# A change to a kernel

A Trainium2 kernel in raw Bass. Each change is traced through the code before it is run; then its result is given, and at the end why.

## The inputs

From the reference program:

~~~python
D_MODEL = 1024
BATCH = 1
SEQ = 256
DEPTH = 2
DEC_BATCH = 1
DEC_SEQ = 1024
PAST_LEN = 256
GRID_W = 64
HEAD_DIM = 64
A_HEADS = 8
A_KV_HEADS = 2
A_GROUP = A_HEADS // A_KV_HEADS
A_WIDTH = A_HEADS * HEAD_DIM
B_HEADS = 4
B_QK_DIM = 32
B_V_DIM = 64
B_WIDTH = B_HEADS * B_V_DIM
C_HEADS = 4
C_DK = 32
C_DV = 64
C_WIDTH = C_HEADS * C_DV
GATE_RANK = 16
GLA_TAU = 16.0
CHUNK = 64
D_MIX = A_WIDTH + B_WIDTH + C_WIDTH
Q_BLOCK = 128
ROPE_THETA = 10000.0
EPS = 1e-6
IN_SIZES = (A_WIDTH, A_KV_HEADS * HEAD_DIM, A_KV_HEADS * HEAD_DIM,
            B_HEADS * 2 * B_QK_DIM, B_HEADS * 2 * B_QK_DIM, B_WIDTH,
            C_HEADS * C_DK, C_HEADS * C_DK, C_WIDTH, 2 * GATE_RANK, D_MIX)
IN_WIDTH = sum(IN_SIZES)
kernel_name = 'hybrid_diffusion_parallel_heads_step'
~~~

The reference program's inputs, by name, type and shape:

~~~text
x_prompt: float32 [1, 256, 1024]
x_sample: float32 [1, 1024, 1024]
c: float32 [1, 1024]
cache_a_k: float32 [1, 2, 2, 256, 64]
cache_a_v: float32 [1, 2, 2, 256, 64]
cache_b_k: float32 [1, 2, 4, 256, 64]
cache_b_v: float32 [1, 2, 4, 256, 64]
state_c_fwd: float32 [1, 2, 4, 32, 64]
state_c_bwd: float32 [1, 2, 4, 32, 64]
c_ctx: float32 [1024]
w_mod: float32 [2, 1024, 3072]
b_mod: float32 [2, 3072]
g_pre: float32 [2, 1024]
g_post: float32 [2, 1024]
w_in: float32 [2, 1024, 3104]
w_out: float32 [2, 1024, 1024]
a_q_gain: float32 [2, 64]
a_k_gain: float32 [2, 64]
b_lambda_q1: float32 [2, 32]
b_lambda_k1: float32 [2, 32]
b_lambda_q2: float32 [2, 32]
b_lambda_k2: float32 [2, 32]
b_out_gain: float32 [2, 64]
c_gate_w_fwd: float32 [2, 16, 128]
c_gate_b_fwd: float32 [2, 128]
c_gate_w_bwd: float32 [2, 16, 128]
c_gate_b_bwd: float32 [2, 128]
c_out_gain: float32 [2, 64]
~~~

## The kernel

This version passes the check below. Parts that the changes do not touch are left out, as marked.

~~~python
from contextlib import ExitStack
import concourse.bass as bass
from concourse import mybir
F32 = mybir.dt.float32
F32R = mybir.dt.float32r
ACT = mybir.ActivationFunctionType
ALU = mybir.AluOpType
AX_X = mybir.AxisListType.X
P = 128
D_MODEL = 1024
DEPTH = 2
SEQ, DEC_SEQ, PAST = 256, 1024, 256
GRID_W = 64
HEAD_DIM = 64
A_HEADS, A_KV = 8, 2
B_HEADS, B_QK, B_V = 4, 32, 64
C_HEADS, C_DK, C_DV = 4, 32, 64
RANK, TAU = 16, 16.0
EPS = 1e-6
ROPE_THETA = 10000.0
KD = D_MODEL // P
TS = DEC_SEQ // P
TP = SEQ // P
T = TS + TP
TOK = T * P
NB = 512
Z_COLS = 3 * NB
C_COL0 = Z_COLS
LR_COL0 = C_COL0 + NB
U_COL0 = LR_COL0 + 2 * RANK
IN_WIDTH = U_COL0 + D_MODEL
BLOCKS = [("z", 2 * NB, NB), ("z", 0, NB), ("z", NB, NB), ("c", C_COL0, NB), ("lr", LR_COL0, P),
          ("u", U_COL0, NB), ("u", U_COL0 + NB, NB)]
Z_BLOCKS = 3
RING = 12
STAGES = 3
def tile_rows(t):
    return slice(t * P, (t + 1) * P)
class Chain:
    def __init__(self, eng, sem):
        self.eng, self.sem, self.n = eng, sem, 0
    def __call__(self, ins):
        self.n += 1
        ins.then_inc(self.sem, 1)
        self.eng.wait_ge(self.sem, self.n)
class ProjectionFront:
    def __init__(self, nc, ctx, l, io, per, s):
        self.l, self.io, self.per, self.s = l, io, per, s
        self.stage = ctx.enter_context(nc.sbuf_tensor("w_stage", [P, STAGES, NB], F32))
        self.xs = ctx.enter_context(nc.sbuf_tensor("x_tiles", [P, 2, D_MODEL], F32))
        self.xn = ctx.enter_context(nc.sbuf_tensor("x_normed", [P, D_MODEL], F32))
        self.ss = ctx.enter_context(nc.sbuf_tensor("x_stats", [P, 3, T], F32))
        self.tp = [ctx.enter_context(nc.psum_tensor(f"h_tr{i}", [P, KD, P], F32)) for i in range(2)]
    def load_x(self, sp, t):
        s, io = self.s, self.io
        if t >= 2:
            sp.wait_ge(s["p_xn"], t - 1)
        new, old, r = ((io["y_sample"], io["x_sample"], t * P) if t < TS
                       else (io["y_prompt"], io["x_prompt"], (t - TS) * P))
        with sp.If(self.l < 1):
            sp.dma_start(self.xs[:, t % 2, :], old[r:r + P, :]).then_inc(s[f"p_x{t % 2}"], 16)
        with sp.Else():
            sp.dma_start(self.xs[:, t % 2, :], new[r:r + P, :]).then_inc(s[f"p_x{t % 2}"], 16)
    def load_w(self, sp, first, end):
        s = self.s
        for n in range(first, min(end, KD * len(BLOCKS))):
            (_, c0, cols), k = BLOCKS[n // KD], n % KD
            if n >= STAGES:
                sp.wait_ge(s["p_wlo"], n - STAGES + 1)
            sp.dma_start(self.stage[:, n % STAGES, 0:cols],
                         self.io["w_in"][bass.ds(self.l, 1), k * P:(k + 1) * P, c0:c0 + cols].rearrange("a p n -> (a p) n")
                         ).then_inc(s[f"p_w{n % STAGES}"], 16)
    def square(self, act, t):
        s, ss = self.s, self.ss
        act.wait_ge(s[f"p_x{t % 2}"], 16 * (t // 2 + 1))
        if t:
            act.wait_ge(s["p_turned"], t)
        act.activation(self.xn[:, :], self.xs[:, t % 2, :], ACT.Square, accum_out=ss[:, 0, t:t + 1]).then_inc(s["p_sq"], 1)
        act.wait_ge(s["p_sq"], t + 1)
        act.activation(ss[:, 1, t:t + 1], ss[:, 0, t:t + 1], ACT.Sqrt, bias=self.per["eps"][:, :],
                       scale=1.0 / D_MODEL).then_inc(s["p_std"], 1)
    def norm_x(self, dve, t):
        s, ss = self.s, self.ss
        dve.wait_ge(s["p_std"], t + 1)
        dve.reciprocal(ss[:, 2, t:t + 1], ss[:, 1, t:t + 1]).then_inc(s["p_rstd"], 1)
        dve.wait_ge(s["p_rstd"], t + 1)
        dve.tensor_scalar(self.xn[:, :], self.xs[:, t % 2, :], ss[:, 2, t:t + 1], None, ALU.mult).then_inc(s["p_xn"], 1)
    def turn(self, pe, t):
        s = self.s
        pe.wait_ge(s["p_xn"], t + 1)
        if t >= 2:
            pe.wait_ge(s["p_h32"], t - 1)
        for k in range(KD):
            mm = pe.transpose(self.tp[t % 2][:, k, :], self.xn[:, k * P:(k + 1) * P], self.per["ident"][:, :])
        mm.then_inc(s["p_turned"], 1)
def modulation_block(nc, l, io, per, f, s):
    NT = 3 * KD
    WST, KH = 4, KD // 2
    CH = 3 * D_MODEL // NB
    MB = NB // P
    with ExitStack() as ctx:
        def sb(name, shape, dt=F32):
            return ctx.enter_context(nc.sbuf_tensor(name, shape, dt))
# ... lines 104 to 116 left out
        acc = [ctx.enter_context(nc.psum_tensor(f"mod_acc{i}", [P, NB], F32)) for i in range(2)]
        tr = ctx.enter_context(nc.psum_tensor("mod_tr", [P, NB], F32))
        col = ctx.enter_context(nc.psum_tensor("mod_col", [P, NT, 4], F32))
        block = ctx.enter_context(nc.Block())
        def layer(ap):
            return ap[bass.ds(l, 1)]
        @block.sync
        def _(sp):
            def load_w(i):
                c, k0 = i // 2, (i % 2) * KH
                if i >= WST:
                    sp.wait_ge(s["m_lo"], i - WST + 1)
                src = io["w_mod"][bass.ds(l, 1), k0 * P:(k0 + KH) * P, c * NB:(c + 1) * NB]
                sp.dma_start(wst[:, i % WST, :, :], src.rearrange("a (k p) n -> p (a k) n", p=P)).then_inc(s[f"m_w{i % WST}"], 16)
            for i in range(WST):
                load_w(i)
            sp.dma_start(rows[0:NT, :], layer(io["b_mod"]).rearrange("a (m p) -> (a m) p", p=P)).then_inc(s["m_small"], 16)
            sp.dma_start(rows[NT:NT + KD, :], layer(io["g_pre"]).rearrange("a (m p) -> (a m) p", p=P)).then_inc(s["m_small"], 16)
# ... lines 135 to 140 left out
            C = C_HEADS * C_DK
# ... lines 142 to 146 left out
            for i in range(WST, 2 * CH):
                load_w(i)
            f.load_x(sp, 0)
            f.load_x(sp, 1)
            f.load_w(sp, 0, STAGES)
        @block.tensor
        def _(pe):
            def turn(c):
                pe.wait_ge(s["m_evac"], c + 1)
                for m in range(MB):
                    mm = pe.transpose(col[:, c * MB + m, :], parts[:, c, m * P:(m + 1) * P], per["ident"][0:4, 0:4])
                mm.then_inc(s["m_turned"], 1)
            pe.wait_ge(s["m_cond"], 2)
            for i in range(2 * CH):
                c = i // 2
                pe.wait_ge(s["m_lo"], i + 1)
                if i % 2 == 0 and c >= 2:
                    pe.wait_ge(s["m_evac"], c - 1)
                for kk in range(KH):
                    for q, w in enumerate((w_hi, w_lo)):
                        mm = pe.matmul(acc[c % 2][:, :], cond[:, (i % 2) * KH + kk, :], w[:, i % 2, kk, :],
                                       start=(i % 2 == 0 and kk == 0 and q == 0), stop=(i % 2 == 1 and kk == KH - 1 and q == 1))
                mm.then_inc(s["m_used"], 1)
                if i % 2 and c:
                    turn(c - 1)
            f.turn(pe, 0)
# ... lines 173 to 176 left out
        def _(act):
            def hi(i):
                act.wait_ge(s[f"m_w{i % WST}"], 16 * (i // WST + 1))
                if i >= 2:
                    act.wait_ge(s["m_used"], i - 1)
                act.copy(w_hi[:, i % 2, :, :], wst[:, i % WST, :, :]).then_inc(s["m_hi"], 1)
            hi(0)
            hi(1)
            for c in range(CH):
# ... lines 186 to 189 left out
                act.wait_ge(s["m_used"], 2 * c + 2)
                act.copy(parts[:, c, :], acc[c % 2][0:4, :]).then_inc(s["m_evac"], 1)
                if c + 1 < CH:
                    hi(2 * c + 3)
# ... lines 194 to 225 left out
def projection_block(nc, l, io, per, f, s):
    with ExitStack() as ctx:
        def sb(name, shape, dt=F32):
            return ctx.enter_context(nc.sbuf_tensor(name, shape, dt))
# ... lines 230 to 234 left out
        h32 = sb("h32", [P, KD, P])
        zt = sb("z_raw", [P, 3, NB])
        zo = sb("z_out", [P, 3, NB])
        tm = sb("z_tmp", [P, 3, NB])
        hst = sb("head_stats", [P, 2, 3, A_HEADS])
        zp = [ctx.enter_context(nc.psum_tensor(f"z_acc{i}", [P, NB], F32)) for i in range(4)]
        block = ctx.enter_context(nc.Block())
        Zs, Us = io["Zs"], io["Us"]
        NW = KD * len(BLOCKS)
        def group(t):
            return 0 if t < TS else 1
        uses = []
        for b, (kind, _, _) in enumerate(BLOCKS):
            if kind in ("z", "u"):
                uses += [(b, kind, t) for t in range(T)]
            elif kind == "c":
                uses += [(b, f"cT{m}", tb) for m in range(2) for tb in range(3)] + [(b, "cv", t) for t in range(T)]
            else:
                uses += [(b, "lr", tb) for tb in range(3)]
        first_use = {b: min(i for i, u in enumerate(uses) if u[0] == b) for b in range(len(BLOCKS))}
        last_use = {b: max(i for i, u in enumerate(uses) if u[0] == b) for b in range(len(BLOCKS))}
        U_USE0 = first_use[len(BLOCKS) - 2]
        def new_stores(slot, i):
            return sum(2 for j in range(slot, i, 3) if j % T >= TS and BLOCKS[j // T][1] > 0)
        def tok_block(tb):
            return slice(tb * NB, min((tb + 1) * NB, TOK))
        def free_ring(eng, n):
            b, k = divmod(n - RING, KD)
            if k < KD - 1:
                eng.wait_ge(s["p_wfree"], b * (KD - 1) + k + 1)
            else:
                eng.wait_ge(s["p_acc"], last_use[b] + 1)
        @block.sync
        def _(sp):
            def store_z(b, t):
                i = b * T + t
                sp.wait_ge(s["p_zo"], i + 1)
                c0 = BLOCKS[b][1]
                sp.dma_start(Zs[tile_rows(t), c0:c0 + NB], zo[:, i % 3, :]).then_inc(s[f"p_out{i % 3}"], 16)
                if t >= TS:
                    rows = slice((t - TS) * P, (t - TS + 1) * P)
                    outs = {0: (), NB: (("new_a_k", 0, A_KV), ("new_a_v", A_KV * HEAD_DIM, A_KV)),
                            2 * NB: (("new_b_k", 0, B_HEADS), ("new_b_v", B_HEADS * B_V, B_HEADS))}[c0]
                    for name, c, heads in outs:
                        dst = io[name][bass.ds(l, 1), :, rows, :].rearrange("a h t d -> t (a h) d")
                        sp.dma_start(dst, zo[:, i % 3, c:c + heads * HEAD_DIM].rearrange("t (h d) -> t h d", h=heads)
                                     ).then_inc(s[f"p_new{i % 3}"], 16)
            def store_u(b, t):
                j = (b - len(BLOCKS) + 2) * T + t
                i = Z_BLOCKS * T + j
                sp.wait_ge(s["p_ev"], U_USE0 + j + 1)
                c0 = BLOCKS[b][1] - U_COL0
                sp.dma_start(Us[tile_rows(t), c0:c0 + NB], zo[:, i % 3, :]).then_inc(s[f"p_out{i % 3}"], 16)
            ahead = 4 + STAGES
            f.load_x(sp, 2)
            f.load_w(sp, STAGES, KD)
            f.load_x(sp, 3)
            for b, (kind, _, _) in enumerate(BLOCKS):
                f.load_w(sp, (b + 1) * KD, (b + 1) * KD + ahead)
                for t in range(T):
                    if b == 0 and t + 4 < T:
                        f.load_x(sp, t + 4)
                    if t == T - 2:
                        f.load_w(sp, (b + 1) * KD + ahead, (b + 2) * KD)
                    if kind == "z":
                        store_z(b, t)
                    elif kind == "u":
                        store_u(b, t)
            n = Z_BLOCKS * T + 2 * T
            for i in range(3):
                sp.wait_ge(s[f"p_out{i}"], 16 * len(range(i, n, 3)))
                sp.wait_ge(s[f"p_new{i}"], 16 * new_stores(i, Z_BLOCKS * T))
        @block.tensor
        def _(pe):
            def product(i, acc, lhs, rhs, b, w_first):
                if i >= 4:
                    pe.wait_ge(s["p_ev"], i - 3)
                last = i == last_use[b]
                for k in range(KD):
                    n = b * KD + k
                    slot = n % RING
                    if i == first_use[b]:
                        pe.wait_ge(s["p_wlo"], n + 1)
                    parts = ((h_hi, w_hi), (h_hi, w_lo), (h_lo, w_hi))
                    for q, (hh, ww) in enumerate(parts):
                        w_ap, h_ap = ww[:, slot, rhs if not w_first else lhs], hh[:, k, lhs if not w_first else rhs]
                        mm = pe.matmul(acc, w_ap if w_first else h_ap, h_ap if w_first else w_ap,
                                       start=(k == 0 and q == 0), stop=(k == KD - 1 and q == 2))
                        if last and q == 2 and k < KD - 1:
                            mm.then_inc(s["p_wfree"], 1)
                if last:
# ... lines 326 to 329 left out
            for i, (b, what, j) in enumerate(uses):
                acc = zp[i % 4]
                if b == 0:
                    pe.wait_ge(s["p_h"], j + 1)
                if what in ("z", "u"):
                    product(i, acc[:, :], tile_rows(j), slice(0, NB), b, False)
                elif what == "cv":
                    product(i, acc[:, 0:2 * P], tile_rows(j), slice(2 * P, 4 * P), b, False)
                else:
                    m = 0 if what == "lr" else int(what[2])
                    tb = tok_block(j)
                    product(i, acc[:, 0:tb.stop - tb.start], slice(m * P, (m + 1) * P), tb, b, True)
                if b == 0 and j + 2 < T:
                    f.turn(pe, j + 2)
        @block.scalar
        def _(act):
            def hi_h(t):
                act.wait_ge(s["p_h32"], t + 1)
                act.copy(h_hi[:, :, tile_rows(t)], h32[:, :, :]).then_inc(s["p_hhi"], 1)
            def hi_w(n):
                cols = BLOCKS[n // KD][2]
                act.wait_ge(s[f"p_w{n % STAGES}"], 16 * (n // STAGES + 1))
                if n >= RING:
                    free_ring(act, n)
                act.copy(w_hi[:, n % RING, 0:cols], stage[:, n % STAGES, 0:cols]).then_inc(s["p_whi"], 1)
            def evacuate(i):
                b, what, j = uses[i]
                act.wait_ge(s["p_acc"], i + 1)
                acc = zp[i % 4]
                if what == "z":
                    if i >= 3:
                        act.wait_ge(s["p_zo"], i - 2)
                    act.copy(zt[:, i % 3, :], acc[:, :]).then_inc(s["p_ev"], 1)
                elif what == "u":
                    q = Z_BLOCKS * T + i - U_USE0
                    act.wait_ge(s[f"p_out{q % 3}"], 16 * len(range(q % 3, q, 3)))
                    act.activation(zo[:, q % 3, :], acc[:, :], ACT.Silu).then_inc(s["p_ev"], 1)
                elif what == "cv":
                    act.copy(per["cv"][:, j, :], acc[:, 0:2 * P]).then_inc(s["p_ev"], 1)
                else:
                    tb = tok_block(j)
                    rows = 2 * RANK if what == "lr" else P
                    dst = per["lrT"] if what == "lr" else per["cqT"] if what == "cT0" else per["ckT"]
                    act.copy(dst[0:rows, tb], acc[0:rows, 0:tb.stop - tb.start]).then_inc(s["p_ev"], 1)
            def head_std(i):
                if BLOCKS[i // T][1] > NB:
                    return
                heads = A_HEADS if BLOCKS[i // T][1] == 0 else A_KV
                n = i - T + 1
                act.wait_ge(s["p_hss"], n)
                act.activation(hst[:, i % 2, 1, 0:heads], hst[:, i % 2, 0, 0:heads], ACT.Sqrt, bias=per["eps"][:, :],
                               scale=1.0 / HEAD_DIM).then_inc(s["p_hstd"], 1)
            for n in range(STAGES):
                hi_w(n)
            hi_h(0)
            hi_w(3)
            hi_w(4)
            hi_h(1)
            f.square(act, 2)
            for n in range(5, KD):
                hi_w(n)
            for i, (b, what, j) in enumerate(uses):
                if i == last_use[b] and b + 1 < len(BLOCKS):
                    for k in range(4, KD):
                        hi_w((b + 1) * KD + k)
                evacuate(i)
                if 0 < i <= Z_BLOCKS * T:
                    head_std(i - 1)
                if b == 0 and j + 2 < T:
                    hi_h(j + 2)
                    if j + 3 < T:
                        f.square(act, j + 3)
                if i == first_use[b] and b + 1 < len(BLOCKS):
                    for k in range(4):
                        hi_w((b + 1) * KD + k)
        @block.gpsimd
        def _(pool):
            for n in range(NW):
                cols = BLOCKS[n // KD][2]
                pool.wait_ge(s["p_whi"], n + 1)
                pool.tensor_tensor(w_lo[:, n % RING, 0:cols], stage[:, n % STAGES, 0:cols],
                                   w_hi[:, n % RING, 0:cols].bitcast(F32), ALU.subtract).then_inc(s["p_wlo"], 1)
        @block.vector
        def _(dve):
            do = Chain(dve, s["p_dve"])
            def affine(t):
                g = group(t)
                dve.wait_ge(s["p_turned"], t + 1)
                if t:
                    dve.wait_ge(s["p_h"], t)
                for k in range(KD):
                    ins = dve.tensor_scalar(h32[:, k, :], tp[t % 2][:, k, :], per["h_scale"][:, g, k:k + 1],
                                            per["h_shift"][:, g, k:k + 1], ALU.mult, ALU.add)
                ins.then_inc(s["p_h32"], 1)
            def lo_h(t):
                dve.wait_ge(s["p_hhi"], t + 1)
                dve.tensor_tensor(h_lo[:, :, tile_rows(t)], h32[:, :, :], h_hi[:, :, tile_rows(t)].bitcast(F32),
                                  ALU.subtract).then_inc(s["p_h"], 1)
            def heads_view(ap, heads):
                return ap.rearrange("p (h d) -> p h d", h=heads)
            def rope(dst, src, t, heads, half, cos, sin, tmp):
                d = heads_view(dst, heads)
                x = heads_view(src, heads)
                w = dst.shape[1] // heads
                c = cos[:, t, :].unsqueeze(1).broadcast_to([P, heads, w])
                do(dve.tensor_tensor(d, x, c, ALU.mult))
                x4 = src.rearrange("p (h g e f) -> p h g e f", h=heads, e=2, f=half)
                t4 = tmp.rearrange("p (h g e f) -> p h g e f", h=heads, e=2, f=half)
                s3 = sin[:, t, :].rearrange("p (g e f) -> p g e f", e=2, f=half)
                g = w // (2 * half)
                for e in range(2):
                    sn = s3[:, :, e, :].unsqueeze(1).broadcast_to([P, heads, g, half])
                    do(dve.tensor_tensor(t4[:, :, :, e, :], x4[:, :, :, 1 - e, :], sn, ALU.mult))
                return dve.tensor_tensor(dst, dst, tmp, ALU.add)
            def head_sums(i):
                c0 = BLOCKS[i // T][1]
                if c0 > NB:
                    return
                heads = A_HEADS if c0 == 0 else A_KV
                dve.wait_ge(s["p_ev"], i + 1)
                w = heads * HEAD_DIM
                do(dve.tensor_tensor(tm[:, 0, 0:w], zt[:, i % 3, 0:w], zt[:, i % 3, 0:w], ALU.mult))
                dve.tensor_reduce(hst[:, i % 2, 0, 0:heads], heads_view(tm[:, 0, 0:w], heads), AX_X,
                                  ALU.add).then_inc(s["p_hss"], 1)
            def finish_tile(i):
                b, t = divmod(i, T)
                c0 = BLOCKS[b][1]
                z, o = zt[:, i % 3, :], zo[:, i % 3, :]
                dve.wait_ge(s["p_ev"], i + 1)
                if i >= 3:
                    dve.wait_ge(s[f"p_out{i % 3}"], 16 * (i // 3))
                    if new_stores(i % 3, i):
                        dve.wait_ge(s[f"p_new{i % 3}"], 16 * new_stores(i % 3, i))
                if c0 <= NB:
                    heads = A_HEADS if c0 == 0 else A_KV
                    w = heads * HEAD_DIM
                    dve.wait_ge(s["p_hstd"], i - T + 1)
                    do(dve.reciprocal(hst[:, i % 2, 2, 0:heads], hst[:, i % 2, 1, 0:heads]))
                    zv = heads_view(z[:, 0:w], heads)
                    do(dve.tensor_tensor(heads_view(tm[:, 1, 0:w], heads), zv,
                                         hst[:, i % 2, 2, 0:heads].unsqueeze(2).broadcast_to([P, heads, HEAD_DIM]), ALU.mult))
                    gain = per["gains"][:, 0 if c0 == 0 else 1, :].unsqueeze(1).broadcast_to([P, heads, HEAD_DIM])
                    if t < TS:
                        do(dve.tensor_tensor(heads_view(tm[:, 2, 0:w], heads), heads_view(tm[:, 1, 0:w], heads), gain, ALU.mult))
                        last = rope(o[:, 0:w], tm[:, 2, 0:w], t, heads, 16, per["cosA"], per["sinA"], tm[:, 1, 0:w])
                    else:
                        last = dve.tensor_tensor(heads_view(o[:, 0:w], heads), heads_view(tm[:, 1, 0:w], heads), gain, ALU.mult)
                    if c0 == NB:
                        do(last)
                        do(dve.tensor_copy(o[:, P:2 * P], z[:, P:2 * P]))
                        if t < TS:
                            last = rope(o[:, 2 * P:NB], z[:, 2 * P:NB], t, 2 * B_HEADS, 8, per["cosB"], per["sinB"], tm[:, 1, 0:2 * P])
                        else:
                            last = dve.tensor_copy(o[:, 2 * P:NB], z[:, 2 * P:NB])
                else:
                    do(dve.tensor_copy(o[:, 2 * P:NB], z[:, 2 * P:NB]))
                    if t < TS:
                        last = rope(o[:, 0:2 * P], z[:, 0:2 * P], t, 2 * B_HEADS, 8, per["cosB"], per["sinB"], tm[:, 1, 0:2 * P])
                    else:
                        last = dve.tensor_copy(o[:, 0:2 * P], z[:, 0:2 * P])
                last.then_inc(s["p_zo"], 1)
# ... lines 491 to 495 left out
            for i, (b, what, j) in enumerate(uses):
                if b == 0 and j + 2 < T:
                    affine(j + 2)
                    lo_h(j + 2)
# ... lines 500 to 505 left out
CHUNK = 64
NC_S, NC_P = DEC_SEQ // CHUNK, SEQ // CHUNK
S_SLOTS = NC_S + 1 + NC_P + 1
def gla_block(nc, l, io, per, mid, att, s):
    CD, CV = C_HEADS * C_DK, C_HEADS * C_DV
    with ExitStack() as ctx:
        def sb(name, shape, dt=F32):
            return ctx.enter_context(nc.sbuf_tensor(name, shape, dt))
        def ps(name):
            return ctx.enter_context(nc.psum_tensor(name, [P, NB], F32))
# ... lines 516 to 533 left out
        def slot0(t):
            return 0 if t < TS else NC_S + 1
        def step_of(d, t, c):
            n = 2 * (t if t < TS else t - TS) + c
            chunks = NC_S if t < TS else NC_P
            return n if d == 0 else chunks - 1 - n
# ... lines 540 to 568 left out
            def running_sums(t):
                if t >= 2:
                    pe.wait_ge(s["g_exp"], t - 1)
                for d in range(2):
                    mm = pe.matmul(cum_ps[t % 2][:, d * P:(d + 1) * P], gate[:, t, d * CD:(d + 1) * CD], per["tri"][:, d, :],
                                   start=True, stop=True)
                mm.then_inc(s["g_cum"], 1)
# ... lines 576 to 624 left out
            def blockdiag(t):
                b = t % 2
                pool.wait_ge(s["g_qt"], t + 1)
                if t >= 2:
                    pool.wait_ge(s["g_at"], 2 * t - 2)
                for d in range(2):
                    ins = pool.tensor_tensor(qbd[:, b, d, :, :], qt[:, t, d, :].unsqueeze(1).broadcast_to([P, C_HEADS, P]),
                                             per["bdmask"][:, :].unsqueeze(2).broadcast_to([P, C_HEADS, P]), ALU.mult)
                ins.then_inc(s["g_qbd"], 1)
# ... lines 634 to 694 left out
            def both(ap):
                return ap.unsqueeze(1).broadcast_to([P, 2, P])
            def scale_qk(t):
                b = t % 2
                dve.wait_ge(s["g_exp"], t + 1)
                if t >= 2:
                    dve.wait_ge(s["g_at"], 2 * t - 2)
                q, k = both(per["cqT"][:, tile_rows(t)]), both(per["ckT"][:, tile_rows(t)])
                dve.scalar_tensor_tensor(out=qt[:, t, :, :], in0=q, scalar=float(C_DK) ** -0.5, in1=ex[:, b, 0, :, :],
                                         op0=ALU.mult, op1=ALU.mult).then_inc(s["g_qt"], 1)
                dve.tensor_tensor(kt[:, b, 0, :, :], k, ex[:, b, 1, :, :], ALU.mult)
                dve.tensor_tensor(kt[:, b, 1, :, :], k, ex[:, b, 2, :, :], ALU.mult).then_inc(s["g_mul"], 1)
            def advance(d, t, c):
                n = slot0(t) + step_of(d, t, c)
                do(dve.scalar_tensor_tensor(out=st[:, d, n + 1, :], in0=st[:, d, n, :], scalar=el[:, t, d, c:c + 1],
                                            in1=st[:, d, n + 1, :], op0=ALU.mult, op1=ALU.add))
# ... lines 711 to 734 left out
            def join(n):
                t = backward[n]
                dve.wait_ge(s["g_inter"], n + 1)
                dve.tensor_tensor(oc[:, t, :], cum_ps[n % 2][:, 0:CV], oi[:, t, :], ALU.add).then_inc(s["g_oc"], 1)
# ... lines 739 to 748 left out
KT = (PAST + DEC_SEQ + SEQ) // P
KT_S = (PAST + DEC_SEQ) // P
KEYS = KT * P
ATT_STEPS = KT_S + 1
PREP = 30
PREP_AT = (3, 3, 4, 4, 4, 3, 3, 3, 3, 0, 0)
PREP_Q, PREP_MAX, PREP_LAST = 3, 6, 27
HALF = 5
QK_W = {"A": HEAD_DIM, "B": B_QK}
SPLIT_CHAIN = {"A": 4, "B": 5}
def attention_front(nc, ctx):
    def sb(name, shape, dt=F32):
        return ctx.enter_context(nc.sbuf_tensor(name, shape, dt))
    return {
        "kraw": {u: sb(f"k_raw{u}", [P, KT, QK_W[u]]) for u in "AB"},
        "qraw": {u: sb(f"q_raw{u}", [P, T, QK_W[u]]) for u in "AB"},
        "v": {u: sb(f"v{u}", [P, KT, HEAD_DIM + 1]) for u in "AB"},
        "kst": {u: sb(f"k_stack{u}", [P, KT, P], F32R) for u in "AB"},
        "qst": {u: sb(f"q_stack{u}", [P, T, P], F32R) for u in "AB"},
        "qst2": sb("q_stackA2", [P, T, P], F32R)}
def load_part(sp, s, l, io, u, dst, h, what, sem):
    w = HEAD_DIM if what == "v" else QK_W[u]
    if u == "A":
        kv = h // (A_HEADS // A_KV)
        c = {"q": h * HEAD_DIM, "k": A_HEADS * HEAD_DIM + kv * HEAD_DIM,
             "v": (A_HEADS + A_KV) * HEAD_DIM + kv * HEAD_DIM}[what]
    else:
        base, nb = (A_HEADS + 2 * A_KV) * HEAD_DIM, B_HEADS * 2 * B_QK
        c = {"q": base + h * B_QK, "k": base + nb + h * B_QK, "v": base + 2 * nb + (h // 2) * B_V}[what]
    src = io["Zs"][:, bass.ds(c, w)].rearrange("(t p) d -> p t d", p=P)
    first = 0 if what == "q" else PAST // P
    sp.dma_start(dst[:, first:, 0:w], src).then_inc(s[sem], 16)
    if what != "q":
        cache = io[f"cache_{u.lower()}_{what}"]
        head = h // (A_HEADS // A_KV) if u == "A" else h // 2
        c0 = (h % 2) * B_QK if (u == "B" and what == "k") else 0
        src = cache[bass.ds(l, 1), bass.ds(head, 1), :, bass.ds(c0, w)].rearrange("a b (t p) d -> p (a b t) d", p=P)
        sp.dma_start(dst[:, 0:first, 0:w], src).then_inc(s[sem], 16)
def load_qk(sp, s, l, io, att, u, h):
    load_part(sp, s, l, io, u, att["kraw"][u], h, "k", f"a_raw{u}")
    load_part(sp, s, l, io, u, att["qraw"][u], h, "q", f"a_raw{u}")
def load_v(sp, s, l, io, att, u, h):
    load_part(sp, s, l, io, u, att["v"][u], h, "v", f"a_v{u}")
def split(pool, s, per, att, u, h, chain0):
    n = [0]
    def do(ins):
        n[0] += 1
        ins.then_inc(s["a_pool"], 1)
        pool.wait_ge(s["a_pool"], chain0 + n[0])
    def copy(dst, src):
        one = per["one"][:, :].unsqueeze(2).broadcast_to(list(src.shape))
        return pool.tensor_tensor(dst, src, one, ALU.mult)
# ... lines 801 to 815 left out
def attention_block(nc, l, io, per, mid, att, s):
    A, B = "A", "B"
    W = {A: HEAD_DIM, B: B_QK}
    KR = {A: P, B: 3 * B_QK + 2}
    SCALE = {A: float(HEAD_DIM) ** -0.5, B: float(B_QK) ** -0.5}
    with ExitStack() as ctx:
        def sb(name, shape, dt=F32):
            return ctx.enter_context(nc.sbuf_tensor(name, shape, dt))
# ... lines 824 to 834 left out
        sc = [ctx.enter_context(nc.psum_tensor(f"scores{i}", [P, 2, NB], F32)) for i in range(2)]
        ob = ctx.enter_context(nc.psum_tensor("att_out", [P, 2, NB], F32))
        wk = [ctx.enter_context(nc.psum_tensor(f"work{i}", [P, NB], F32)) for i in range(2)]
        block = ctx.enter_context(nc.Block())
        m_cols = {A: qst2[:, :, HEAD_DIM:HEAD_DIM + 2], B: qst[B][:, :, 3 * B_QK:KR[B]]}
        TURNS = A_HEADS
        def step0(u, h):
            return h * 2 * ATT_STEPS + (0 if u == A else ATT_STEPS)
        def unit(u, h):
            return 2 * h + (0 if u == A else 1)
        @block.sync
        def _(sp):
            with sp.Fori(0, TURNS - 1) as h:
                for u in (A, B):
                    sp.wait_ge(s[f"a_split{u}"], h + 1)
                    load_qk(sp, s, l, io, att, u, h + 1)
                    sp.wait_ge(s["a_pv"], step0(u, h) + ATT_STEPS)
                    load_v(sp, s, l, io, att, u, h + 1)
        @block.gpsimd
        def _(pool):
            nA, nB = SPLIT_CHAIN[A], SPLIT_CHAIN[B]
            with pool.Fori(0, TURNS - 1) as h:
                pool.wait_ge(s["a_work"], PREP * (unit(A, h) + 1))
                split(pool, s, per, att, A, h + 1, (h + 1) * (nA + nB))
                pool.wait_ge(s["a_work"], PREP * (unit(B, h) + 1))
                split(pool, s, per, att, B, h + 1, (h + 1) * (nA + nB) + nA)
        @block.tensor
        def _(pe):
            def prep(u, h, i):
                p = unit(u, h)
                bank = wk[i % 2]
                first_unit = isinstance(h, int) and h == 0 and u == A
                if i < 2:
                    if not first_unit:
                        pe.wait_ge(s["a_wkdve"], (PREP - PREP_MAX) * p - 1 + i)
                elif i < PREP_MAX:
                    pe.wait_ge(s["a_wkact"], PREP_MAX * p + i - 1)
                elif i < PREP_MAX + 2:
                    pe.wait_ge(s["a_wkact"], PREP_MAX * p + PREP_MAX)
                else:
# ... lines 875 to 879 left out
                if i < PREP_Q:
                    for j in range(4):
                        mm = pe.matmul(bank[:, j * P:(j + 1) * P], kst[u][:, 4 * i + j, :], per["ident_r"][:, :],
                                       start=True, stop=True)
                elif i < PREP_MAX or i >= PREP_LAST:
                    g = i - (PREP_Q if i < PREP_MAX else PREP_LAST)
                    src = qst2 if u == A and i >= PREP_LAST else qst[u]
                    for t in range(4 * g, min(4 * g + 4, T)):
                        mm = pe.matmul(bank[:, (t - 4 * g) * P:(t - 4 * g + 1) * P], src[:, t, :], per["ident_r"][:, :],
# ... lines 889 to 901 left out
            def scores(u, h, j):
                n = step0(u, h) + j
                if not (isinstance(h, int) and h == 0 and u == A and j < 2):
                    pe.wait_ge(s["a_exp"], n - 1)
                if j == 0:
# ... lines 907 to 919 left out
            def weigh(u, h, j, part):
# ... lines 921 to 932 left out
                for t, probs, key in work:
                    o = ob[:, t // HALF, (t % HALF) * (HEAD_DIM + 1):(t % HALF + 1) * (HEAD_DIM + 1)]
                    mm = pe.matmul(o, probs, v[u][:, key, :], start=(j == 0 and t % HALF == 0),
                                   stop=(j == KT_S - 1 or (j == KT_S and key == KT - 1)), skip_group_check=True)
                if part == 1:
                    mm.then_inc(s["a_pv"], 1)
            def run_unit(u, h, nxt):
                def prep_uses(first, n):
                    for i in range(first, first + n):
                        prep(*nxt, i)
                def scores_ahead(j):
                    if j + 2 < ATT_STEPS:
                        scores(u, h, j + 2)
                    elif nxt:
                        scores(*nxt, j + 2 - ATT_STEPS)
                done = 0
                for j in range(ATT_STEPS):
                    n = PREP_AT[j] if nxt else 0
                    if j == 0:
# ... lines 952 to 955 left out
                        weigh(u, h, j, 1)
                    elif done < PREP_LAST:
                        prep_uses(done, (n + 1) // 2)
                        weigh(u, h, j, 0)
# ... lines 960 to 979 left out
        def _(act):
# ... lines 981 to 993 left out
            def exps(u, h, j):
                n = step0(u, h) + j
                b = (j + (0 if u == A else ATT_STEPS)) % 2
                act.wait_ge(s["a_scores"], n + 1)
                if j == 2:
                    act.wait_ge(s["a_pv"], n - 1)
                if j < KT_S:
                    act.activation(pr[:, b, :], sc[b][:, :, :].rearrange("p c n -> p (c n)"), ACT.Exp,
                                   scale=SCALE[u]).then_inc(s["a_exp"], 1)
                else:
                    act.activation(pr[:, b, :].rearrange("p (c n) -> p c n", c=2)[:, :, 0:SEQ], sc[b][:, :, 0:SEQ], ACT.Exp,
                                   scale=SCALE[u]).then_inc(s["a_exp"], 1)
            def run_unit(u, h, nxt):
                for j in range(ATT_STEPS):
                    exps(u, h, j)
                    if nxt and j < 2:
                        for i in range(3 * j, 3 * j + 3):
                            stand(*nxt, i)
                    if not nxt and j == ATT_STEPS // 2:
                        act.wait_ge(s["g_css"], 1)
                        act.activation(stats[:, 1, :, :], stats[:, 0, :, :], ACT.Sqrt, bias=per["eps"][:, :],
                                       scale=1.0 / C_DV).then_inc(s["g_cstd"], 1)
# ... lines 1016 to 1024 left out
            def own(u, h, n):
                return 2 * unit(u, h) + n
# ... lines 1027 to 1049 left out
            def output(u, h):
                p = unit(u, h)
                o = ob[:, :, 0:HALF * (HEAD_DIM + 1)].rearrange("p b (t e) -> p b t e", e=HEAD_DIM + 1)
                dve.wait_ge(s["a_pv"], step0(u, h) + ATT_STEPS)
                dve.reciprocal(rs[:, :, :], o[:, :, :, HEAD_DIM]).then_inc(s["a_rs"], 1)
                dve.wait_ge(s["a_rs"], p + 1)
                if u == A:
                    dst = mid["oa"][:, :, bass.ds(h * HEAD_DIM, HEAD_DIM)].rearrange("p (b t) e -> p b t e", b=2)
                else:
                    dst = mid["ob"][:, bass.ds(h, 1), :, :].rearrange("p a (b t) e -> p (a b) t e", b=2)
                r = rs[:, :, :].unsqueeze(3).broadcast_to([P, 2, HALF, HEAD_DIM])
                dve.tensor_tensor(dst, o[:, :, :, 0:HEAD_DIM], r, ALU.mult).then_inc(s["a_out"], 1)
            def gla_norm():
                do = Chain(dve, s["g_norm"])
                oc = mid["oc"]
                do(dve.tensor_tensor(csq[:, :, :], oc[:, :, :], oc[:, :, :], ALU.mult))
                dve.tensor_reduce(stats[:, 0, :, :], csq[:, :, :].rearrange("p t (h e) -> p t h e", h=C_HEADS), AX_X,
                                  ALU.add).then_inc(s["g_css"], 1)
                dve.wait_ge(s["g_cstd"], 1)
                do(dve.reciprocal(stats[:, 2, :, :], stats[:, 1, :, :]))
                o4 = oc[:, :, :].rearrange("p t (h e) -> p (t h) e", h=C_HEADS)
                r3 = stats[:, 2, :, :].rearrange("p t h -> p (t h)").unsqueeze(2).broadcast_to([P, T * C_HEADS, C_DV])
                do(dve.tensor_tensor(o4, o4, r3, ALU.mult))
                do(dve.tensor_tensor(o4, o4, per["gains"][:, 3, :].unsqueeze(1).broadcast_to([P, T * C_HEADS, C_DV]), ALU.mult))
# ... lines 1074 to 1086 left out
def output_block(nc, l, io, per, mid, s):
    BV = B_HEADS * B_V
    AW = A_HEADS * HEAD_DIM
    with ExitStack() as ctx:
        def sb(name, shape, dt=F32):
            return ctx.enter_context(nc.sbuf_tensor(name, shape, dt))
# ... lines 1093 to 1108 left out
        tp = [ctx.enter_context(nc.psum_tensor(f"m_tr{i}", [P, KD, P], F32)) for i in range(2)]
        yp = [ctx.enter_context(nc.psum_tensor(f"y_acc{i}", [P, D_MODEL], F32)) for i in range(2)]
        block = ctx.enter_context(nc.Block())
        def group(t):
            return 0 if t < TS else 1
        @block.sync
        def _(sp):
            def load_tile(t):
                if t >= 2:
                    sp.wait_ge(s["o_mix"], t - 1)
                sp.dma_start(su[:, t % 2, :], io["Us"][tile_rows(t), :]).then_inc(s[f"o_su{t % 2}"], 16)
                if t >= 2:
                    sp.wait_ge(s["o_y"], t - 1)
                new, old, r = ((io["y_sample"], io["x_sample"], t * P) if t < TS
                               else (io["y_prompt"], io["x_prompt"], (t - TS) * P))
                with sp.If(l < 1):
                    sp.dma_start(xt[:, t % 2, :], old[r:r + P, :]).then_inc(s[f"o_x{t % 2}"], 16)
                with sp.Else():
                    sp.dma_start(xt[:, t % 2, :], new[r:r + P, :]).then_inc(s[f"o_x{t % 2}"], 16)
            def store(t):
                dst, r = (io["y_sample"], t * P) if t < TS else (io["y_prompt"], (t - TS) * P)
                sp.wait_ge(s["o_y"], t + 1)
                sp.dma_start(dst[r:r + P, :], yt[:, t % 2, :]).then_inc(s[f"o_st{t % 2}"], 16)
# ... lines 1132 to 1145 left out
        def _(pe):
# ... lines 1147 to 1151 left out
            def turn(t):
                pe.wait_ge(s["o_mix"], t + 1)
                if t >= 2:
                    pe.wait_ge(s["o_mlo"], t - 1)
                for k in range(KD):
                    mm = pe.transpose(tp[t % 2][:, k, :], mx[:, k * P:(k + 1) * P], per["ident"][:, :])
                mm.then_inc(s["o_turned"], 1)
            turn(0)
            turn(1)
            for t in range(T):
# ... lines 1162 to 1166 left out
                for c in range(2):
                    cols = slice(c * NB, (c + 1) * NB)
                    for k in range(KD):
                        if t == 0:
                            pe.wait_ge(s["o_wlo"], k + 1)
                        for q, (mm_, ww) in enumerate(((m_hi, w_hi), (m_hi, w_lo), (m_lo, w_hi))):
                            mm = pe.matmul(yp[t % 2][:, cols], mm_[:, t % 2, k, :], ww[:, k, cols],
                                           start=(k == 0 and q == 0), stop=(k == KD - 1 and q == 2))
                mm.then_inc(s["o_acc"], 1)
                if t + 2 < T:
                    turn(t + 2)
        @block.scalar
        def _(act):
            def b_std(t):
                act.wait_ge(s["o_bss"], t + 1)
                act.activation(bst[:, t % 2, 1, :], bst[:, t % 2, 0, :], ACT.Sqrt, bias=per["eps"][:, :],
                               scale=1.0 / B_V).then_inc(s["o_bstd"], 1)
            def hi(t):
                act.wait_ge(s["o_turned"], t + 1)
                if t >= 2:
                    act.wait_ge(s["o_acc"], t - 1)
                act.copy(m_hi[:, t % 2, :, :], tp[t % 2][:, :, :]).then_inc(s["o_mhi"], 1)
            def w_split(k):
                act.wait_ge(s[f"o_w{k % 2}"], 16 * (k // 2 + 1))
                act.copy(w_hi[:, k, :], wst[:, k % 2, :]).then_inc(s["o_whi"], 1)
# ... lines 1192 to 1205 left out
            for t in range(T):
# ... lines 1207 to 1209 left out
                if t >= 2:
                    act.wait_ge(s[f"o_st{t % 2}"], 16 * (t // 2))
                act.activation(yt[:, t % 2, :], yp[t % 2][:, :], ACT.Square, accum_out=yst[:, 0, t:t + 1]).then_inc(s["o_sq"], 1)
                act.wait_ge(s["o_sq"], t + 1)
                act.activation(yst[:, 1, t:t + 1], yst[:, 0, t:t + 1], ACT.Sqrt, bias=per["eps"][:, :],
# ... lines 1215 to 1225 left out
            def b_diff(t):
                o = mid["ob"]
                if t >= 2:
                    dve.wait_ge(s["o_mix"], t - 1)
                do(dve.scalar_tensor_tensor(out=bo[:, t % 2, :, :], in0=o[:, 1::2, t, :], scalar=per["neg_lam"][:, 0:1],
                                            in1=o[:, 0::2, t, :], op0=ALU.mult, op1=ALU.add))
                do(dve.tensor_tensor(bsq[:, :, :], bo[:, t % 2, :, :], bo[:, t % 2, :, :], ALU.mult))
                dve.tensor_reduce(bst[:, t % 2, 0, :], bsq[:, :, :], AX_X, ALU.add).then_inc(s["o_bss"], 1)
# ... lines 1234 to 1246 left out
            def lo(t):
                dve.wait_ge(s["o_mhi"], t + 1)
                dve.tensor_tensor(m_lo[:, t % 2, :, :], tp[t % 2][:, :, :], m_hi[:, t % 2, :, :].bitcast(F32),
                                  ALU.subtract).then_inc(s["o_mlo"], 1)
            def w_lo_part(k):
                dve.wait_ge(s["o_whi"], k + 1)
                dve.tensor_tensor(w_lo[:, k, :], wst[:, k % 2, :], w_hi[:, k, :].bitcast(F32), ALU.subtract).then_inc(s["o_wlo"], 1)
            def finish(t):
                b, g = t % 2, group(t)
                dve.wait_ge(s["o_std"], t + 1)
                do(dve.reciprocal(yst[:, 2, t:t + 1], yst[:, 1, t:t + 1]))
                dve.wait_ge(s["o_gpcopy"], 2)
                dve.scalar_tensor_tensor(out=yt[:, b, :], in0=yp[b][:, :], scalar=yst[:, 2, t:t + 1], in1=gp[:, g, :],
                                         op0=ALU.mult, op1=ALU.mult).then_inc(s["o_y1"], 1)
                dve.wait_ge(s["o_y1"], t + 1)
                dve.wait_ge(s[f"o_x{b}"], 16 * (t // 2 + 1))
                dve.tensor_tensor(yt[:, b, :], yt[:, b, :], xt[:, b, :], ALU.add).then_inc(s["o_y"], 1)
# ... lines 1264 to 1284 left out
def prologue_block(nc, io, per, s):
    with ExitStack() as ctx:
        crow = ctx.enter_context(nc.sbuf_tensor("cond_rows", [2 * KD, P], F32))
        tr = ctx.enter_context(nc.psum_tensor("cond_tr", [P, NB], F32))
# ... lines 1289 to 1297 left out
        def _(sp):
            for dst, src in loads:
                sp.dma_start(dst, src).then_inc(s["c_load"], 16)
        @block.vector
        def _(dve):
            dve.memset(per["eps"][:, :], EPS).then_inc(s["c_set"], 1)
            dve.memset(per["gate_w"][:, :], 0.0).then_inc(s["c_set"], 1)
            dve.memset(per["lrT"][2 * RANK:2 * RANK + 1, :], 1.0).then_inc(s["c_set"], 1)
            dve.memset(per["one"][:, :], 1.0).then_inc(s["c_set"], 1)
            dve.wait_ge(s["c_load"], 16 * len(loads))
            dve.tensor_copy(per["ident_r"][:, :], per["ident"][:, :]).then_inc(s["c_set"], 1)
            dve.wait_ge(s["c_set"], 5)
        @block.tensor
        def _(pe):
            pe.wait_ge(s["c_load"], 16 * len(loads))
            pe.transpose(tr[:, 0:2 * KD], crow[:, :], per["ident"][0:2 * KD, 0:2 * KD]).then_inc(s["c_tr"], 1)
        @block.scalar
        def _(act):
            act.wait_ge(s["c_tr"], 1)
            act.activation(per["cond"][:, :, :].rearrange("p k g -> p g k"), tr[:, 0:2 * KD].rearrange("p (g k) -> p g k", g=2),
                           ACT.Silu).then_inc(s["c_silu"], 1)
            act.wait_ge(s["c_silu"], 1)
SEMS = (["c_load", "c_set", "c_tr", "c_silu"]
        + ["m_small", "m_used", "m_tr", "m_dot", "m_exp", "m_dve"] + ["m_hi", "m_lo", "m_evac", "m_turned", "m_cond"] + [f"m_w{i}" for i in range(4)]
        + ["p_x0", "p_x1", "p_xn", "p_wlo", "p_whi", "p_zo", "p_ev", "p_turned", "p_h32", "p_hhi", "p_h", "p_acc", "p_wfree",
           "p_sq", "p_std", "p_hss", "p_hstd", "p_rstd", "p_dve"]
        + ["g_zero", "g_st0", "g_chain", "g_new", "g_min", "g_pre", "g_gate", "g_exp", "g_cum", "g_mul", "g_k2t", "g_tr", "g_am",
           "g_at", "g_dsm", "g_ds", "g_oi", "g_o", "g_oc", "g_inter", "g_act", "g_abs", "g_ln", "g_css", "g_cstd", "g_dve", "g_norm", "g_qbd", "g_qt", "g_bwd"]
        + ["a_ones", "a_rawA", "a_rawB", "a_vA", "a_vB", "a_splitA", "a_splitB", "a_pv", "a_pool", "a_work", "a_wkdve", "a_wkact",
           "a_nm", "a_exp", "a_scores", "a_out", "a_own", "a_rs"]
        + ["o_mix", "o_su0", "o_su1", "o_y", "o_x0", "o_x1", "o_st0", "o_st1", "o_wlo", "o_w0", "o_w1", "o_diag", "o_gp", "o_mlo",
           "o_turned", "o_gpcopy", "o_y1", "o_acc", "o_bss", "o_bstd", "o_mhi", "o_whi", "o_sq", "o_std", "o_dve"]
        + [f"p_w{i}" for i in range(STAGES)] + [f"p_out{i}" for i in range(3)] + [f"p_new{i}" for i in range(3)])
def program(nc, io):
    with ExitStack() as ctx:
        def sb(name, shape, dt=F32):
            return ctx.enter_context(nc.sbuf_tensor(name, shape, dt))
        s = {n: ctx.enter_context(nc.semaphore(n)) for n in SEMS}
# ... lines 1336 to 1345 left out
        io["Zs"] = nc.dram_tensor("z_scratch", [TOK, Z_COLS], F32).ap()
        io["Us"] = nc.dram_tensor("u_scratch", [TOK, D_MODEL], F32).ap()
        prologue_block(nc, io, per, s)
        with nc.Fori(0, DEPTH) as l:
# ... lines 1350 to 1353 left out
            with ExitStack() as branch:
                mid = {n: branch.enter_context(nc.sbuf_tensor(n, shape, F32)) for n, shape in (
# ... lines 1356 to 1362 left out
_OUTS = {"y_prompt": (1, SEQ, D_MODEL), "y_sample": (1, DEC_SEQ, D_MODEL),
# ... lines 1364 to 1374 left out
    def rope(d):
        half = d // 4
        freq = (f(ROPE_THETA) ** (-np.arange(half, dtype=f) / f(half))).astype(f)
        cos, sin = [], []
        for pos in (t // GRID_W, t % GRID_W):
            ang = pos.astype(f)[:, None] * freq[None, :]
            cos += [np.cos(ang), np.cos(ang)]
            sin += [-np.sin(ang), np.sin(ang)]
        return np.stack([np.concatenate(cos, 1), np.concatenate(sin, 1)]).astype(f)
# ... lines 1384 to 1386 left out
def kernel(**inputs):
# ... lines 1388 to 1392 left out
    for name, a in {**inputs, **shape_constants()}.items():
        a = np.ascontiguousarray(a)
        arrays[f"in_{name}"] = a
        io[name] = nc.dram_tensor(f"in_{name}", a.shape, mybir.dt.from_np(a.dtype), kind="ExternalInput").ap()
    for name, shape in _OUTS.items():
        io[name] = nc.dram_tensor(f"out_{name}", shape, F32, kind="ExternalOutput").ap()
# ... lines 1399 to 1407 left out
~~~

## The check

Each version is built for the chip and then run in the instruction-level simulator with its race detector on. The run must end, and the outputs must be finite and agree with the reference within bounds. A version can fail by a data race, a semaphore race, a deadlock, NaN or inf, wrong values, a read of memory that it has not written, or a refusal by the build. The simulator fills memory that was never written with NaN and refuses most reads of bytes that still belong to an earlier tile.

## Change 1, to the kernel above

~~~diff
--- before.py
+++ after.py
@@ -33,7 +33,7 @@
           ("u", U_COL0, NB), ("u", U_COL0 + NB, NB)]
 Z_BLOCKS = 3
 RING = 12
-STAGES = 3
+STAGES = 4
 def tile_rows(t):
     return slice(t * P, (t + 1) * P)
 class Chain:
@@ -285,17 +285,15 @@
                 sp.wait_ge(s["p_ev"], U_USE0 + j + 1)
                 c0 = BLOCKS[b][1] - U_COL0
                 sp.dma_start(Us[tile_rows(t), c0:c0 + NB], zo[:, i % 3, :]).then_inc(s[f"p_out{i % 3}"], 16)
-            ahead = 4 + STAGES
             f.load_x(sp, 2)
             f.load_w(sp, STAGES, KD)
             f.load_x(sp, 3)
             for b, (kind, _, _) in enumerate(BLOCKS):
-                f.load_w(sp, (b + 1) * KD, (b + 1) * KD + ahead)
                 for t in range(T):
                     if b == 0 and t + 4 < T:
                         f.load_x(sp, t + 4)
-                    if t == T - 2:
-                        f.load_w(sp, (b + 1) * KD + ahead, (b + 2) * KD)
+                    if t == (2 if b == 0 else 0):
+                        f.load_w(sp, (b + 1) * KD, (b + 2) * KD)
                     if kind == "z":
                         store_z(b, t)
                     elif kind == "u":
@@ -359,6 +357,11 @@
                 if what == "z":
                     if i >= 3:
                         act.wait_ge(s["p_zo"], i - 2)
+                    if BLOCKS[b][1] <= NB:
+                        w = (A_HEADS if BLOCKS[b][1] == 0 else A_KV) * HEAD_DIM
+                        if i > T:
+                            act.wait_ge(s["p_hss"], i - T)
+                        act.activation(tm[:, 0, 0:w], acc[:, 0:w], ACT.Square)
                     act.copy(zt[:, i % 3, :], acc[:, :]).then_inc(s["p_ev"], 1)
                 elif what == "u":
                     q = Z_BLOCKS * T + i - U_USE0
@@ -382,7 +385,6 @@
             for n in range(STAGES):
                 hi_w(n)
             hi_h(0)
-            hi_w(3)
             hi_w(4)
             hi_h(1)
             f.square(act, 2)
@@ -399,7 +401,7 @@
                     hi_h(j + 2)
                     if j + 3 < T:
                         f.square(act, j + 3)
-                if i == first_use[b] and b + 1 < len(BLOCKS):
+                if i == first_use[b] + (4 if b == 0 else 0) and b + 1 < len(BLOCKS):
                     for k in range(4):
                         hi_w((b + 1) * KD + k)
         @block.gpsimd
@@ -448,7 +450,6 @@
                 heads = A_HEADS if c0 == 0 else A_KV
                 dve.wait_ge(s["p_ev"], i + 1)
                 w = heads * HEAD_DIM
-                do(dve.tensor_tensor(tm[:, 0, 0:w], zt[:, i % 3, 0:w], zt[:, i % 3, 0:w], ALU.mult))
                 dve.tensor_reduce(hst[:, i % 2, 0, 0:heads], heads_view(tm[:, 0, 0:w], heads), AX_X,
                                   ALU.add).then_inc(s["p_hss"], 1)
             def finish_tile(i):
~~~

### Trace

1. Hunks in order.
 - `STAGES = 4`: `w_stage` becomes [P, 4, NB], which adds 2048 B per partition. Semaphores `p_w0..p_w3`, the slot `n % 4`, and the `load_w` threshold `n - 4 + 1` follow it.
 - SP loop: `ahead` and its two loads go. One `load_w((b+1)*KD, (b+2)*KD)` takes their place, at t = 2 for b = 0 and at t = 0 otherwise.
 - `evacuate`: a new ACT `Square` from `acc` to `tm[:, 0, 0:w]`, with a wait on `p_hss`.
 - ACT prologue: `hi_w(3)` leaves the middle, because `range(STAGES)` now covers it.
 - ACT loop: `hi_w` of the next block's first four parts moves, for b = 0, from i = 0 to i = 4.
 - `head_sums`: the DVE square into `tm[:, 0]` goes; the reduce stays.

2. Constants. T = 8 + 2 = 10, KD = 8, seven blocks, so 56 weight parts. Uses 0 to 9 belong to block 0, so `first_use[0]` = 0 and `last_use[0]` = 9.

3. Stage slots. In the modulation block SP runs `f.load_w(sp, 0, STAGES)`, so parts 0..3 fill slots 0..3 unguarded, with nothing in them before. The projection block goes on with `load_w(sp, STAGES, KD)`, parts 4..7, waiting `p_wlo` >= 1, 2, 3, 4. Part 4 reuses slot 0 only after the pool has subtracted part 0. `hi_w(n)` waits `p_w{n % 4}` at `16 * (n // 4 + 1)`: part 4 needs 32 on `p_w0`, part 15 needs 64 on `p_w3`. Counts and slots agree. `SEMS` builds `p_w{i}` from the same `STAGES`.

4. ACT prologue. It issues `hi_w(0..3)`, `hi_h(0)`, `hi_w(4)`, `hi_h(1)`, `square(2)`, `hi_w(5..7)`. Every part 0..7 appears once, in ascending order, as `p_whi` counting by the pool requires. After it `p_whi` is 8 and the pool can bring `p_wlo` to 8, no further.

5. SP through block 0, by hand. Before the loop: `load_x(2)`, parts 4..7, `load_x(3)`. At t = 0: `load_x(4)`, `store_z(0,0)` on `p_zo` >= 1. At t = 1: `load_x(5)`, `store_z(0,1)` on `p_zo` >= 2. At t = 2: `load_x(6)`, then `load_w(8, 16)`, and only then `store_z(0,2)`. `load_x(7)` comes at t = 3.

6. Does SP get through `load_w(8, 16)`? The wait is `sp.wait_ge(s["p_wlo"], n - STAGES + 1)`. Parts 8, 9, 10 and 11 need 5, 6, 7 and 8, which step 4 supplies. Part 12 needs 9. The ninth increment of `p_wlo` is the pool's n = 8, which waits `p_whi` >= 9, which is ACT's `hi_w(8)`. So SP stands at part 12 until ACT issues `hi_w(8)`.

7. When does ACT issue `hi_w(8)`? The condition `i == first_use[b] + (4 if b == 0 else 0)` puts it at i = 4, at the end of the loop body. Earlier in that same body, with b = 0 and j = 4, stand `evacuate(4)`, `hi_h(6)` and, since 7 < 10, `f.square(act, 7)`. The first `hi_w` for parts beyond 7 elsewhere is at i = 9, so there is no earlier source.

8. What does `square(7)` wait for? `act.wait_ge(s[f"p_x{t % 2}"], 16 * (t // 2 + 1))` with t = 7 is `p_x1` >= 64. Slot 1 receives tiles 1, 3, 5, 7, each 16. By the point SP has reached in step 6, tiles 1, 3 and 5 are issued: 48. The fourth is `load_x(7)`, issued by SP at t = 3, behind the part-12 wait.

9. Could another line break the ring? SP waits for `hi_w(8)`; ACT waits for `load_x(7)`; each lies later in the other's own in-order stream. `load_x` is called for tiles 0 and 1 in the modulation block, 2 and 3 before the loop, and `t + 4` inside it, so tile 7 has one source. The only printed increment of `p_wlo` is the pool's. The gap in `product` (lines 326 to 329) follows `if last:` on the tensor engine and issues no SP or ACT instruction. If ACT stops even earlier for some other wait, the ring still does not open. The cycle therefore does not depend on timing.

10. Comparison with the earlier order, as a check on the reading. With `STAGES = 3`, SP before t = 0 issued parts 8..14; part 11 needed `p_wlo` >= 9, so `hi_w(8)`, at i = 0 after `square(3)`. Tile 3 had already been issued before the loop, and parts 12, 13 and 14 needed 10, 11 and 12, all given by `hi_w(8..11)`. That order has no cycle; the new placement at t = 2 and i = 4 makes one.

11. Earlier trips in the new order. `square(6)` at i = 3 needs `p_x0` >= 64, that is `load_x(6)`, issued at t = 2 ahead of `load_w`. So i = 3 is served and i = 4 is the first body that asks for a tile behind the blockage.

12. The new ACT Square. Is `tm[:, 0]` overwritten while DVE reduces it? For i > T the wait is `p_hss` >= i - T; use 11 needs 1, the increment of the reduce of use 10; use 29 needs 19, that of use 28. Use 10 has no earlier reader. `rope` uses `tm[:, 1]` as scratch, never slot 0. In the other direction DVE waits `p_ev` >= i + 1, raised by the copy issued after the Square on the same engine; the Trainium skill gives ScalarE's queue as strict FIFO. Whether the race detector accepts that completion edge for the Square, which has no increment of its own, is not fixed by the printed lines. Its operands, PSUM in and SBUF fp32 out, are legal for ScalarE, and the bytes in `tm[:, 0, 0:w]` are written under that name before the reduce reads them.

13. Later blocks. For b = 1, parts 16..23 are loaded at t = 0; part 23 needs `p_wlo` >= 20, and `hi_w(16..19)` at i = 10 gives it. No second cycle appears there.

14. Space. 2 KiB more per partition; the total cannot be formed because allocations are left out.

15. Weighing. The SP and ACT cycle around part 12 and tile 7 is certain on every schedule, already in layer 0, and lies in block 0, before the Square of use 10 could run at all. The possible ordering doubt in step 12 is never met. The forecast is that the kernel stops: SP on `p_wlo` >= 9, ACT on `p_x1` >= 64, with the other engines starving behind them.

Verdict before the run: it deadlocks (chance of passing: 3 in 100).

### Result

The version deadlocked.

~~~text
DeadlockException: Deadlock detected!
simulate(): machine quiescent with 19 timeline(s) still parked — deadlock:
  core 0 I-1291: parked on SemWait { wait: SyncWait { sync_type: semaphore, id: 121, ant_name: Some("p_xn"), wait_mode: sem_ge_imm, wait_value: Some(8), wait_reg: None }, receive_overhead_ns: 12 }
  core 0 I-3017: parked on SemWait { wait: SyncWait { sync_type: semaphore, id: 120, ant_name: Some("p_x1"), wait_mode: sem_ge_imm, wait_value: Some(64), wait_reg: None }, receive_overhead_ns: 4 }
  core 0 I-3448: parked on SemWait { wait: SyncWait { sync_type: semaphore, id: 123, ant_name: Some("p_whi"), wait_mode: sem_ge_imm, wait_value: Some(9), wait_reg: None }, receive_overhead_ns: 35 }
[cut]
~~~

## Trying a fix

Steps 6 to 8 found this cycle. p_x1 >= 64 is ACT in square(7); p_whi >= 9 is the pool at part 8; p_xn >= 8 is the tensor engine in turn(7). The fault is the t = 2 placement: load_x(7) must be issued before part 12 is awaited.

~~~diff
--- before.py
+++ after.py
@@ -293,5 +293,5 @@
                     if b == 0 and t + 4 < T:
                         f.load_x(sp, t + 4)
-                    if t == (2 if b == 0 else 0):
+                    if t == (3 if b == 0 else 0):
                         f.load_w(sp, (b + 1) * KD, (b + 2) * KD)
                     if kind == "z":
~~~

At t = 3 SP issues load_x(7), then parts 8 to 11, and parks at part 12. ACT at i = 4 passes square(7) and issues hi_w(8..11), giving p_wlo 9 to 12 for parts 12 to 15. Tile 8 is not needed until i = 5. Finishing tile 5 needs only store 2, already issued. Space is unchanged. The main risk is the never-reached Square, whose completion rests on the following copy; the same pattern stands in scale_qk. Chance of passing: 88 in 100.

The patched version passed the check.

The run confirms that t = 3 opens the cycle, and that the Square and the four stages pass the check; it was not run on a chip. The patch cures the fault and gives up only the t = 2 start of block 1's weight loads. "load_x(7) must be issued before part 12 is awaited" holds only with `hi_w(8)` left at i = 4: by the code, i = 3 would serve too, behind `square(6)`. That was not run. Both placements also rest on the vector engine's calls of `norm_x` and `finish_tile`, whose places in its stream are in left-out lines; for t = 3 the run bears them out.

## Why change 1 failed

The rule: a wait in an in-order engine stream may rest only on an instruction whose own engine can reach it without anything that stands behind that wait. It comes from the waits in `load_w`, `hi_w` and `square`. Before the change, `hi_w(8)` stood at i = 0, behind `square(3)`, and `load_x(3)` was issued ahead of the loop, so part 11's wait for it asked for no later tile.

A chip would hang too: the Trainium skill on debugging hangs names an unsatisfiable set of semaphore waits as a usual cause.

The trace in hindsight. The forecast was right, by the true cause, and steps 6 to 8 decided it; they hold. Step 9 rests in part on lines left out of `product`, harmlessly, since they sit in the tensor block. SP's wait, named in step 15, is not among the printed lines of the message. The open doubt of step 12, a Square with no increment of its own, is settled for the checker only: the patched version keeps that Square and the reduce behind the copy's `p_ev`. Step 14's unformed space total is closed for the build.

To carry over. When a change moves prefetch loads and their consumers within in-order engine streams, list for each moved wait which instruction raises it and what that engine must pass first; here a weight load stood ahead of the tile load its consumer needed.
